# A change to a kernel

A Trainium2 kernel in raw Bass. Each change is traced through the code before it is run; then its result is given, and at the end why.

## The inputs

From the reference program:

~~~python
D_MODEL = 1024
BATCH = 1
SEQ = 256
DEPTH = 1
POOL_WIDTH = D_MODEL // 2
POOL_WINDOWS = (2, 4, 8, 16)
N_POOL_GROUPS = 4
POOL_GROUP = POOL_WIDTH // N_POOL_GROUPS
HEAD_DIM = 64
N_Q_HEADS = (D_MODEL // 2) // HEAD_DIM
N_KV_HEADS = N_Q_HEADS // 4
Q_PER_KV = N_Q_HEADS // N_KV_HEADS
ATTN_WIDTH = N_Q_HEADS * HEAD_DIM
KV_WIDTH = N_KV_HEADS * HEAD_DIM
WINDOW = 128
BLOCK = 128
N_BUCKETS = 32
MAX_DISTANCE = 128
N_EXPERTS = 32
TOP_K = 4
D_FF = D_MODEL
SWIGLU_LIMIT = 7.0
SWIGLU_ALPHA = 1.702
RMS_EPS = 1e-5
IN_WIDTH = POOL_WIDTH + ATTN_WIDTH + 2 * KV_WIDTH + 2 * D_MODEL
SPLITS = (POOL_WIDTH,
          POOL_WIDTH + ATTN_WIDTH,
          POOL_WIDTH + ATTN_WIDTH + KV_WIDTH,
          POOL_WIDTH + ATTN_WIDTH + 2 * KV_WIDTH,
          POOL_WIDTH + ATTN_WIDTH + 2 * KV_WIDTH + D_MODEL)
kernel_name = "hybrid_pool_swa_sink_moe"
_drawn_inputs = setup_inputs
def setup_inputs(seed: int = 0) -> dict:
    key = jax.random.key(seed)
    ks = jax.random.split(key, 20)
    f32 = jnp.float32
    n = lambda k, shape, s: jax.random.normal(k, shape, f32) * s
    return {
        "x": n(ks[0], (BATCH, SEQ, D_MODEL), 1.0),
        "norm1_g": 1.0 + n(ks[1], (DEPTH, D_MODEL), 0.02),
        "w_in": n(ks[2], (DEPTH, D_MODEL, IN_WIDTH), D_MODEL ** -0.5),
        "pool_w": n(ks[3], (DEPTH, N_POOL_GROUPS, POOL_GROUP, POOL_GROUP), POOL_GROUP ** -0.5),
        "pool_scale": 1.0 + n(ks[4], (DEPTH, POOL_WIDTH), 0.02),
        "w_pool_proj": n(ks[5], (DEPTH, POOL_WIDTH, D_MODEL), POOL_WIDTH ** -0.5),
        "sinks": n(ks[6], (DEPTH, N_Q_HEADS), 1.0),
        "w_attn_proj": n(ks[7], (DEPTH, ATTN_WIDTH, D_MODEL), ATTN_WIDTH ** -0.5),
        "w_out": n(ks[8], (DEPTH, D_MODEL, D_MODEL), D_MODEL ** -0.5),
        "norm2_g": 1.0 + n(ks[9], (DEPTH, D_MODEL), 0.02),
        "w_router": n(ks[10], (DEPTH, D_MODEL, N_EXPERTS), D_MODEL ** -0.5),
        "b_router": n(ks[11], (DEPTH, N_EXPERTS), 0.01),
        "w_up": n(ks[12], (DEPTH, N_EXPERTS, D_MODEL, 2 * D_FF), D_MODEL ** -0.5),
        "b_up": n(ks[13], (DEPTH, N_EXPERTS, 2 * D_FF), 0.01),
        "w_down": n(ks[14], (DEPTH, N_EXPERTS, D_FF, D_MODEL), D_FF ** -0.5),
        "b_down": n(ks[15], (DEPTH, N_EXPERTS, D_MODEL), 0.01),
        "rel_bias": n(ks[16], (N_BUCKETS, N_Q_HEADS), 0.5),
        "final_g": 1.0 + n(ks[17], (D_MODEL,), 0.02),
    }
def setup_inputs(seed=0):
    import zlib
    import numpy as np
    out = dict(_drawn_inputs(seed))
    spreads = {}
    factors = {'sinks': 2.829, 'b_up': 8.0, 'b_down': 8.0, 'final_g': 2.871}
    for name, (base, spread) in spreads.items():
        noise = np.random.default_rng([zlib.crc32(name.encode()), seed]).standard_normal(out[name].shape)
        drawn = base * np.exp(spread * noise) if base else spread * noise
        out[name] = __import__('jax').numpy.asarray(drawn.astype(out[name].dtype))
    for name, factor in factors.items():
        out[name] = (out[name] * factor).astype(out[name].dtype)
    return out
~~~

## The kernel

This version passes the check below. Parts that the changes do not touch are left out, as marked.

~~~python
import math
from contextlib import ExitStack
import numpy as np
import concourse.bass as bass
from concourse import mybir
F32 = mybir.dt.float32
I32 = mybir.dt.int32
ALU = mybir.AluOpType
ACT = mybir.ActivationFunctionType
AX = mybir.AxisListType
P = 128
D = 1024
SEQ = 256
TT = SEQ // P
KD = D // P
POOL_WIDTH = 512
POOL_WINDOWS = (2, 4, 8, 16)
NG = len(POOL_WINDOWS)
PAD = max(POOL_WINDOWS)
HEADS, KV_HEADS, HD = 8, 2, 64
ATTN_WIDTH = HEADS * HD
KW = ATTN_WIDTH // P
WINDOW = 128
N_BUCKETS, MAX_DISTANCE = 32, 128
MASKED = -1e30
E, TOP_K = 32, 4
LIMIT, ALPHA, EPS = 7.0, 1.702, 1e-5
SLOTS = P // 2
PASSES = E // 2
ROUNDS = SEQ // SLOTS - 1
LISTED = 16
NJ, CH = 4, 512
CF = CH // 2
UNRANKED = 1024.0
R = 10
SLOT = KD * CH
LANDED = 16
C_U, C_KV, C_Q, C_GP, W_POOL, C_GPA, W_ATTN, C_GA, C_GA2, W_OUT0, W_OUT1 = range(11)
MIXER_LOADS = 11
W_IN_LOAD = [C_U, C_Q, C_KV, C_GP, C_GPA, C_GA, C_GA2]
GATE_POOL_AT = POOL_WIDTH + ATTN_WIDTH + 2 * KV_HEADS * HD
GATE_ATTN_AT = GATE_POOL_AT + D
KK, MH = 4, 2
UP_LOADS = 2 * KK
LOADS = UP_LOADS + 2 * MH
EXPERTS_AT = MIXER_LOADS + 1
ALL_LOADS = EXPERTS_AT + PASSES * LOADS
FIRST, LAST = 0, PASSES - 1
IN_PARTS = ([(FIRST, LOADS - 2), (FIRST, LOADS - 1), (FIRST + 1, 0), (FIRST + 1, 1)]
            + [(LAST, load) for load in range(UP_LOADS - 2, LOADS)])
def in_pairs(g):
    return FIRST + 1 < g < LAST - 2
def up_place(g, kk, e):
    return 4 * (kk // 2) + 2 * e + kk % 2 if in_pairs(g) else 2 * kk + e
def up_row(g, i):
    return 2 * (i // 4) + i % 2 if in_pairs(g) else i // 2
# ... lines 57 to 70 left out
LANDED_AT, LANDED_LOADS = count_landed()
UNITS = ([(f"xT{m}", "act") for m in range(4)]
# ... lines 73 to 83 left out
UNIT = {name: n for n, (name, _) in enumerate(UNITS)}
def t5_bucket(dist):
    max_exact = N_BUCKETS // 2
    d = np.maximum(dist, 1).astype(np.float32)
    large = max_exact + (np.log(d / max_exact) / math.log(MAX_DISTANCE / max_exact)
                         * (N_BUCKETS - max_exact)).astype(np.int32)
    large = np.minimum(large, N_BUCKETS - 1)
    return np.where(dist < max_exact, dist, large).astype(np.int32)
def bucket_map():
    dist = 2 * WINDOW - 1 - np.arange(3 * WINDOW)
    inside = (dist >= 0) & (dist < WINDOW)
    rows = np.zeros((N_BUCKETS + 1, 3 * WINDOW), np.float32)
    rows[t5_bucket(np.clip(dist, 0, None))[inside], np.flatnonzero(inside)] = 1.0
    rows[N_BUCKETS, ~inside] = MASKED
    return rows
def hybrid_block_kernel(nc, x, norm1_g, w_in, pool_w, pool_scale, w_pool_proj, sinks, w_attn_proj,
# ... lines 100 to 104 left out
    skew = nc.dram_tensor("skew", [HEADS, 3 * WINDOW], F32, kind="Internal").ap()
    with ExitStack() as ctx:
        def sb(name, shape, dt=F32):
            return ctx.enter_context(nc.sbuf_tensor(name, shape, dt))
        def sem(name):
            return ctx.enter_context(nc.semaphore(name))
        ring = sb("ring", [P, R, SLOT])
        bank = [ctx.enter_context(nc.psum_tensor(f"bank{i}", [P, CH], F32)) for i in range(8)]
# ... lines 113 to 128 left out
        spreadT = u_buf[:, 4 * P:6 * P]
# ... lines 130 to 136 left out
        y = sb("y", [P, D])
        swi = sb("swi", [P, 3 * CF])
        glu, lin, sig = (swi[:, n * CF:(n + 1) * CF] for n in range(3))
        gateT, gate4 = swi[:, CF:2 * CF], swi[:, 2 * CF:3 * CF].rearrange("p (t j e) -> p t j e", t=TT, j=NJ)
        bmap = swi[0:N_BUCKETS + 1, 0:3 * WINDOW]
        x1sq = [swi[:, i * SEQ:(i + 1) * SEQ].rearrange("p (t s) -> p t s", t=TT) for i in range(2)]
        sq_sum = swi[:, 2 * SEQ:3 * SEQ].rearrange("p (t s) -> p t s", t=TT)
# ... lines 144 to 149 left out
        ones, before = row_buf[:, 0:P], row_buf[:, P:2 * P]
# ... lines 151 to 204 left out
        bup_loaded, bdn_loaded, fin_loaded = sem("bup_loaded"), sem("bdn_loaded"), sem("fin_loaded")
# ... lines 206 to 236 left out
        gate4_ready, gateT_done, gateT_copied = sem("gate4_ready"), sem("gateT_done"), sem("gateT_copied")
        bias_done, bias_added = sem("bias_done"), sem("bias_added")
        y0_copied, y1_copied = sem("y0_copied"), sem("y1_copied")
        ids_ready = sem("ids_ready")
        pick_ready, spread_ready, rows_ready = sem("pick_ready"), sem("spread_ready"), sem("rows_ready")
        gather_done, xg_copied = sem("gather_done"), sem("xg_copied")
        spreadT_done, spreadT_copied = sem("spreadT_done"), sem("spreadT_copied")
        scatter_done = sem("scatter_done")
        added = sem("added")
        scaled_ready, result0_ready, result1_ready = sem("scaled_ready"), sem("result0_ready"), sem("result1_ready")
        def emptied_at(name):
            if name == "rstd_rows":
                return hT_ready, KD
            if name.startswith("outT"):
                return x1T_ready, int(name[4:]) + 5
            if name == "squares":
                return std_ready, 2 * TT
            n = UNIT[name]
            by = UNITS[n][1]
            return emptied[by], sum(b == by for _, b in UNITS[:n + 1])
        def load_at(n):
            return full[n % R], LANDED * (n // R + 1)
        up_banks, down_banks, turn_bank, gather_bank = bank[0:4], bank[4:6], bank[6], bank[7]
        scatter_banks = [bank[6], bank[7], bank[4], bank[5]]
        def gate_bufs(j, last):
            at = y if j % 2 and last else swi
            return [at[:, n * CF:(n + 1) * CF] for n in range(3)]
        def slot_of(load):
            return (EXPERTS_AT + load) % R
        block = ctx.enter_context(nc.Block())
        @block.sync
        def _(sp):
            def load_w_in(n, c):
                wide = min(CH, w_in_d.shape[1] - c * CH)
                sp.dma_start(ring[:, n % R, 0:KD * wide].rearrange("p (k n) -> p k n", k=KD),
                             w_in_d[:, c * CH:c * CH + wide].rearrange("(k p) n -> p k n", p=P)).then_inc(full[n % R], LANDED)
            def load_rows(n, src):
                sp.dma_start(ring[:, n % R, :].rearrange("p (k n) -> p k n", n=D),
                             src.rearrange("(k p) n -> p k n", p=P)).then_inc(full[n % R], LANDED)
            def load_expert(slot, load, pair):
                dst = ring[:, slot, :]
                if load < UP_LOADS:
                    kk, e = load // 2, load % 2
                    src = w_up_d[bass.ds(pair * 2 + e, 1)].rearrange("e (p k) n -> p (e k n)", p=P)
                    sp.dma_start(dst, src[:, kk * SLOT:(kk + 1) * SLOT]).then_inc(full[slot], LANDED)
                else:
                    m, e = (load - UP_LOADS) // 2, load % 2
                    src = w_down_d[bass.ds(pair * 2 + e, 1), m * CH:(m + 1) * CH, :].rearrange("e (p k) n -> p (e k n)", p=P)
                    sp.dma_start(dst, src).then_inc(full[slot], LANDED)
            def load_two(g, i):
                slot, e, kk = slot_of(g * LOADS + i), (i // 2) % 2, 2 * (i // 4)
                src = w_up_d[2 * g + e:2 * g + e + 1].rearrange("e (p k) n -> p (e k n)", p=P)
                sp.dma_start(ring[:, slot:slot + 2, :].rearrange("p s n -> p (s n)"),
                             src[:, kk * SLOT:(kk + 2) * SLOT]).then_inc(full[slot], LANDED)
            def load_half(slot, g, load, h, landed):
                part = slice(h * SLOT // 2, (h + 1) * SLOT // 2)
                e = load % 2
                if load < UP_LOADS:
                    src = w_up_d[2 * g + e:2 * g + e + 1].rearrange("e (p k) n -> p (e k n)", p=P)
                    src = src[:, (load // 2) * SLOT:(load // 2 + 1) * SLOT]
                else:
                    m = (load - UP_LOADS) // 2
                    src = w_down_d[2 * g + e:2 * g + e + 1, m * CH:(m + 1) * CH, :].rearrange("e (p k) n -> p (e k n)", p=P)
                sp.dma_start(ring[:, slot, part], src[:, part]).then_inc(landed, 16)
            def load_tail(n):
                src = w_down_d[2 * LAST:2 * LAST + 2, CH:2 * CH, n * CH:(n + 1) * CH].rearrange("e (p k) n -> p e k n", p=P)
                dst = ring[:, slot_of(LAST * LOADS + LOADS - 2 + n), :].rearrange("p (e k n) -> p e k n", e=2, n=CH)
                parts = [slice(0, 4)] if n == 0 else [slice(0, 2), slice(2, 4)]
                for i, ks in enumerate(parts):
                    for e in range(2):
                        sp.dma_start(dst[:, e, ks, :], src[:, e, ks, :]).then_inc(tail_landed[n + i], 16)
# ... lines 308 to 327 left out
            def wait_freed(g, load):
                back = load - R
                if back < 0:
                    back, g = back + LOADS, g - 1
                m = (back - UP_LOADS) // 2
                kk = up_row(g, back)
                if back >= UP_LOADS:
                    sp.wait_ge(down_done, MH * g + m + 1)
                elif kk == KK - 1:
                    sp.wait_ge(cols_done, NJ * (g + 1))
                else:
                    sp.wait_ge(up_done, (KK - 1) * g + kk + 1)
# ... lines 340 to 444 left out
        def _(act):
# ... lines 446 to 449 left out
            def link(ins):
                steps[0] += 1
                ins.then_inc(act_step, 1)
                act.wait_ge(act_step, steps[0])
# ... lines 454 to 489 left out
            def gate_sigmoid(n):
                u = UNIT[gates[n]]
                act.wait_ge(unit_done, u + 1)
                if n >= 2:
                    act.wait_ge(*emptied_at(gates[n - 2]))
                nc.scalar.activation(swi[:, (n % 2) * CF:(n % 2 + 1) * CF], bank[u % 8][:, 0:SEQ],
                                     ACT.Sigmoid).then_inc(sig_ready, 1)
            for c in range(KD - 1):
                gate_sigmoid(c)
            for i in range(1, 6, 2):
# ... lines 500 to 502 left out
                dst = dst.rearrange("p h k q -> p (h k q)") if i < 4 else dst.rearrange("p h q -> p (h q)")
                nc.scalar.copy(dst, bank[u % 8][:, :]).then_inc(emptied["act"], 1)
            for c in range(KD - 1, 2 * KD):
                gate_sigmoid(c)
# ... lines 507 to 526 left out
            for j in range(NJ):
                act.dma_start(bdn[j * E:(j + 1) * E, :], b_down[0][:, j * CF:(j + 1) * CF]).then_inc(bdn_loaded, 16)
            act.wait_ge(centred, 1)
            nc.scalar.activation(expd, dist_max, ACT.Exp).then_inc(expd_ready, 1)
            link(nc.scalar.activation(warm, eps, ACT.Sigmoid))
            def copy_spreadT(g):
                act.wait_ge(spreadT_done, g + 1)
                nc.scalar.copy(spreadT, down_banks[0][:, 0:SEQ]).then_inc(spreadT_copied, 1)
            def copy_hidT(g, m):
                act.wait_ge(hidT_done, g * MH + (m + 1))
                nc.scalar.copy(hidT[:, 4 * m:4 * m + 4, :].rearrange("p k s -> p (k s)"), turn_bank[:, :]).then_inc(hidT_copied, 1)
            def act_pass(g, first=False, last=False):
                copy_spreadT(g)
                if first:
                    act.wait_ge(gateT_done, 1)
                    nc.scalar.copy(gateT, down_banks[1][:, 0:SEQ]).then_inc(gateT_copied, 1)
                for j in range(NJ):
                    glu, lin, sig = gate_bufs(j, last)
                    act.wait_ge(glu_ready, g * NJ + (j + 1))
                    nc.scalar.activation(sig, glu, ACT.Sigmoid, scale=ALPHA).then_inc(sigmoid_ready, 1)
                for m in range(MH):
                    copy_hidT(g, m)
                act.wait_ge(down0_done, g + 1)
                nc.scalar.copy(y[:, 0:CH], down_banks[0][:, :]).then_inc(y0_copied, 1)
            for g in range(PASSES):
                act_pass(g, first=(g == FIRST), last=(g == LAST))
            act.wait_ge(extra_ready, 1)
            extras = act.value_load(n_extra[0:1, 0:1], min_val=0, max_val=LISTED)
            with act.If(extras > 0):
# ... lines 556 to 560 left out
            for n in range(2):
                for t in range(TT):
                    act.wait_ge(added, (extras + PASSES) * 4 + (2 * n + t - 3))
                    link(nc.scalar.activation(squares[:, t, n * CH:(n + 1) * CH], acc[:, t, n * CH:(n + 1) * CH], ACT.Square,
                                              accum_out=ss_half[:, t, n:n + 1]))
# ... lines 566 to 579 left out
        def _(pe):
            def begin(name):
                n = UNIT[name]
                if n >= 8:
                    pe.wait_ge(*emptied_at(UNITS[n - 8][0]))
                return bank[n % 8]
            def keep_warm(b, n):
                for _ in range(n):
                    nc.tensor.matmul(b[:, 0:P], ident[:, :], ident[:, :], start=True, stop=True)
            pe.wait_ge(consts, 4)
            keep_warm(bank[UNIT["u1"]], 4)
            pe.wait_ge(g1_loaded, 16)
            nc.tensor.matmul(bank[UNIT["u0"]][:, 0:KD], g1_rows, ident[0:KD, 0:KD], start=True, stop=True).then_inc(g1_turned, 1)
            keep_warm(bank[UNIT["u1"]], 4)
            bs = [begin(f"xT{m}") for m in range(4)]
# ... lines 595 to 610 left out
            def chunk(n, wide=CH):
                return ring[:, n % R, 0:KD * wide].rearrange("p (k n) -> p k n", k=KD)
            def project(dst, w, c, rhs, kn):
                for k in range(kn):
                    ins = nc.tensor.matmul(dst, w[:, k, c * P:(c + 1) * P], rhs[:, k, :], start=(k == 0), stop=(k == kn - 1))
                return ins
# ... lines 617 to 662 left out
            def gated(kind, at, w_load, rhs, channels, rhs_ready):
                for c in channels:
                    n = W_IN_LOAD[(at + c * P) // CH]
                    pe.wait_ge(*load_at(n))
                    wide = CH if n != C_GA2 else CH // 2
                    b = begin(f"{kind}{c}")
                    project(b[:, 0:SEQ], chunk(n, wide), (at + c * P) % CH // P, hT, KD)
                    if c == 0:
                        pe.wait_ge(*load_at(w_load))
                        pe.wait_ge(*emptied_at(rhs_ready))
                    w = ring[:, w_load % R, :].rearrange("p (k n) -> p k n", n=D)
                    project(b[:, SEQ:2 * SEQ], w, c, rhs, KW).then_inc(unit_done, 1)
# ... lines 675 to 704 left out
            def out_part(c, k):
                w = ring[:, (W_OUT0 + k // 4) % R, :].rearrange("p (k n) -> p k n", n=D)
                return nc.tensor.matmul(outs[c % 4][:, (c // 4) * SEQ:(c // 4 + 1) * SEQ], w[:, k % 4, c * P:(c + 1) * P], mixedT[:, k, :],
                                        start=(k == 0 and c < 4), stop=(k == KD - 1), skip_group_check=True)
# ... lines 709 to 715 left out
            def logits_part(c):
                pe.wait_ge(x1T_ready, c + 1)
                for t in range(TT):
                    ins = nc.tensor.matmul(logit_bank[:, t * E:(t + 1) * E], x1T[:, c, t * P:(t + 1) * P], w_rt[:, c, :],
                                           start=(c == 0 and t == 0), stop=(c == KD - 1), skip_group_check=True)
                return ins
            def squares_part(src, first):
                for t in range(TT):
                    ins = nc.tensor.matmul(square_bank[:, t:t + 1], src[:, t, :], ones[:, 0:1],
                                           start=(first and t == 0), stop=not first, skip_group_check=True)
                return ins
            def turn_back(j, ks):
                t, half = j % 2, j // 2
                for k in ks:
                    ins = nc.tensor.matmul(bank[UNIT[f"back{j}"] % 8][:, k * P:(k + 1) * P],
                                           x1T[:, 4 * half + k, t * P:(t + 1) * P], deal, start=True, stop=True)
                return ins
# ... lines 733 to 749 left out
            pe.wait_ge(x1sq_ready, KD)
            squares_part(x1sq[1], False).then_inc(unit_done, 1)
            logits_part(KD - 1).then_inc(unit_done, 1)
            turn_back(0, [2, 3]).then_inc(unit_done, 1)
# ... lines 754 to 760 left out
            nc.tensor.matmul(b[:, E:2 * E], ones, chosen[:, 0, :], start=True, stop=False)
            nc.tensor.matmul(b[:, E:2 * E], before, chosen[:, 1, :], start=False, stop=True).then_inc(unit_done, 1)
            b = begin("served")
            nc.tensor.matmul(b[:, 0:E], ones, chosen[:, 0, :], start=True, stop=False)
            nc.tensor.matmul(b[:, 0:E], ones, chosen[:, 1, :], start=False, stop=True).then_inc(unit_done, 1)
            def gather(g, lo, hi, b, done):
                pe.wait_ge(pick_ready, g + 1)
                for k in range(lo, hi):
                    for t in range(TT):
                        ins = nc.tensor.matmul(b[:, (k - lo) * P:(k - lo + 1) * P], x1r[:, t, k * P:(k + 1) * P],
                                               pick[:, t, :], start=(t == 0), stop=(t == TT - 1))
                ins.then_inc(done, 1)
            def turn_spread(g):
                pe.wait_ge(spread_ready, g + 1)
                for t in range(TT):
                    ins = nc.tensor.transpose(down_banks[0][:, t * P:(t + 1) * P], spread[:, t, :], ident[:, :])
                ins.then_inc(spreadT_done, 1)
            def turn_gate():
                pe.wait_ge(gate4_ready, 1)
                for t in range(TT):
                    ins = nc.tensor.transpose(down_banks[1][:, t * P:(t + 1) * P], gate4[:, t].rearrange("p j e -> p (j e)"), ident[:, :])
                ins.then_inc(gateT_done, 1)
            def down_bias(t):
                for j in range(NJ):
                    ins = nc.tensor.matmul(bank[4 + j][:, t * CF:(t + 1) * CF], gateT[j * E:(j + 1) * E, t * P:(t + 1) * P], bdn[j * E:(j + 1) * E, :],
                                           start=True, stop=True)
                ins.then_inc(bias_done, 1)
            def up_bias(g, start=True):
                pe.wait_ge(rows_ready, g + 1)
                for j in range(NJ):
                    nc.tensor.matmul(up_banks[j][:, :], row_buf[j * E:(j + 1) * E, 0:P], bup[j * E:(j + 1) * E, :], start=start,
                                     stop=False, skip_group_check=True)
            def turn_hid(g, m):
                pe.wait_ge(hid_ready, g * NJ + 2 * (m + 1))
                if m >= 1:
                    pe.wait_ge(hidT_copied, g * MH + m)
                for c in range(4):
                    ins = nc.tensor.transpose(turn_bank[:, c * P:(c + 1) * P], hid[:, m * CH + c:(m + 1) * CH:4], ident[:, :])
                ins.then_inc(hidT_done, 1)
            def pe_pass(g, slot_load, following, split=False, first=False, second=False):
                def up(k, j, w):
                    for e in range(2):
                        ins = nc.tensor.matmul(up_banks[j][e * SLOTS:(e + 1) * SLOTS, :], xgT[:, k, e * SLOTS:(e + 1) * SLOTS],
                                               w[e].rearrange("p (k n) -> p k n", k=2)[:, k % 2, j * CH:(j + 1) * CH],
                                               start=(first and k == 0), stop=(k == KD - 1), skip_group_check=True)
                    return ins
                for kk in range(KK):
                    if split and kk == 2:
                        keep_warm(gather_bank, 4)
                    if split and kk == KK - 1 or second and kk == 0:
                        w = [ring[:, slot_of(g * LOADS + 2 * kk + e), :] for e in range(2)]
                    else:
                        w = [slot_load(2 * kk + e) for e in range(2)]
                    if first:
                        if kk == 0:
                            pe.wait_ge(begun_copied, 1)
                        if kk == 1:
                            pe.wait_ge(xg_copied, 1)
                        if kk == 2:
                            pe.wait_ge(bup_loaded, 16 * NJ)
                            up_bias(g, start=False)
                            turn_spread(g)
                            turn_gate()
                            pe.wait_ge(xg_copied, 2)
                        if kk == 3:
                            pe.wait_ge(bdn_loaded, 16 * NJ)
                            pe.wait_ge(spreadT_copied, 1)
                            pe.wait_ge(gateT_copied, 1)
                            for t in range(TT):
                                down_bias(t)
                    elif kk % 2 == 0:
                        pe.wait_ge(xg_copied, g * 2 + (kk // 2 + 1))
                    if not first and kk == 1:
                        pe.wait_ge(added, g * 4)
                        turn_spread(g)
                    if kk < KK - 1:
                        for k in (2 * kk, 2 * kk + 1):
                            if second and kk == 0:
                                pe.wait_ge(second_landed[k], 32)
# ... lines 840 to 849 left out
                                gather(g, 4, 8, gather_bank, gather_done)
                        if not (first and kk <= 1):
                            ins.then_inc(up_done, 1)
                    elif split:
                        for k in (2 * kk, 2 * kk + 1):
                            pe.wait_ge(last_up_landed[k % 2], 32)
                            for j in range(NJ):
# ... lines 857 to 861 left out
                            for k in (2 * kk, 2 * kk + 1):
                                ins = up(k, j, w)
                            ins.then_inc(cols_done, 1)
                if first:
                    pe.wait_ge(bias_added, 2)
                turn_hid(g, 0)
                if following:
# ... lines 869 to 872 left out
                pe.wait_ge(hidT_copied, g * MH + 1)
                pe.wait_ge(spreadT_copied, g + 1)
                def down(k, n, w):
                    for e in range(2):
                        ins = nc.tensor.matmul(down_banks[n][e * SLOTS:(e + 1) * SLOTS, :], hidT[:, k, e * SLOTS:(e + 1) * SLOTS], w[e],
                                               start=(k == 0), stop=(k == KD - 1), skip_group_check=True)
                    return ins
# ... lines 880 to 890 left out
                ins.then_inc(down_done, 1)
                if not split:
                    turn_hid(g, 1)
                if following:
                    pe.wait_ge(xg_copied, g * 2 + 3)
                    gather(g + 1, 4, 8, gather_bank, gather_done)
                pe.wait_ge(hidT_copied, g * MH + 2)
                def scatter(q, parts=1):
                    t, n = q % 2, q // 2
                    for i in range(parts):
                        part = slice(i * CH // parts, (i + 1) * CH // parts)
                        if t == 0:
                            pe.wait_ge(*((y0_copied, g + 1) if n == 0 else (y1_copied, 2 * g + (2 if parts == 1 else i + 1))))
                        ins = nc.tensor.matmul(scatter_banks[q][:, part], spreadT[:, t * P:(t + 1) * P],
                                               y[:, n * CH + part.start:n * CH + part.stop], start=True, stop=True)
                    ins.then_inc(scatter_done, 1)
                if split:
                    last = [ring[:, slot_of(g * LOADS + LOADS - 2 + n), :].rearrange("p (e k n) -> p e k n", e=2, n=CH) for n in range(2)]
                    pe.wait_ge(tail_landed[0], 32)
# ... lines 910 to 913 left out
                    for k in (4, 5):
                        down(k, 1, [last[1][:, e, k % 4, :] for e in range(2)])
                    for q in (0, 1):
                        scatter(q)
                    pe.wait_ge(tail_landed[2], 32)
                    for k in (6, 7):
                        ins = down(k, 1, [last[1][:, e, k % 4, :] for e in range(2)])
                    ins.then_inc(down_done, 1)
                    for q in (2, 3):
                        scatter(q, parts=2)
                else:
                    if first:
                        for h in range(2):
# ... lines 927 to 933 left out
                        ins.then_inc((down0_done, down_done)[n], 1)
                    if following:
                        up_bias(g + 1)
                        pe.wait_ge(xg_copied, g * 2 + 4)
                    for q in range(4):
                        scatter(q)
            pe.wait_ge(*emptied_at("back3"))
            keep_warm(gather_bank, 2)
            gather(0, 0, 2, gather_bank, begun)
            keep_warm(bank[4], 3)
            def main_load(g):
                def slot_load(load):
                    i = up_place(g, load // 2, load % 2) if load < UP_LOADS else load
                    slot, loads = LANDED_AT[g, i]
                    pe.wait_ge(full[slot], LANDED * loads)
                    return ring[:, slot_of(g * LOADS + i), :]
                return slot_load
            for g in range(PASSES):
                pe_pass(g, main_load(g), following=(g < LAST), split=(g == LAST), first=(g == FIRST), second=(g == FIRST + 1))
            pe.wait_ge(extra_ready, 1)
            extras = pe.value_load(n_extra[0:1, 0:1], min_val=0, max_val=LISTED)
            extra_slots = [(ALL_LOADS + load - LOADS) % R for load in range(LOADS)]
            with pe.If(extras > 0):
                with pe.Fori(0, extras) as t:
                    def slot_load(load):
                        slot = extra_slots[load]
                        landed = LANDED_LOADS[slot]
                        pe.wait_ge(full[slot], t * (LANDED * extra_slots.count(slot))
                                   + LANDED * (landed + extra_slots[:load + 1].count(slot)))
                        return ring[:, slot, :]
                    pe.wait_ge(added, (t + PASSES) * 4)
                    gather(t + PASSES, 0, 4, gather_bank, gather_done)
                    gather(t + PASSES, 4, 8, turn_bank, gather_done)
# ... lines 967 to 971 left out
        def _(dve):
            steps = [0]
            def link(ins):
                steps[0] += 1
                ins.then_inc(dve_step, 1)
                dve.wait_ge(dve_step, steps[0])
            def unit(name):
                dve.wait_ge(unit_done, UNIT[name] + 1)
                return bank[UNIT[name] % 8]
            def empties(ins):
                ins.then_inc(emptied["dve"], 1)
            def invert_std(t, first):
                dve.wait_ge(std_ready, first + t + 1)
                nc.vector.reciprocal(rstd[:, t:t + 1], std[:, t:t + 1]).then_inc(rstd_ready, 1)
            dve.wait_ge(g1_turned, 1)
            nc.vector.tensor_copy(g1, bank[UNIT["u0"]][:, 0:KD]).then_inc(g1_ready, 1)
            dve.wait_ge(consts, 4)
            for t in range(TT):
# ... lines 990 to 1049 left out
            def gated(kind, c, n):
                b = unit(f"{kind}{c}")
                dve.wait_ge(sig_ready, n + 1)
                s = swi[:, (n % 2) * CF:(n % 2 + 1) * CF]
                if kind == "gate_pool":
                    empties(nc.vector.tensor_tensor(mixedT[:, c, :], s, b[:, SEQ:2 * SEQ], ALU.mult))
                else:
                    if c >= 1:
                        dve.wait_ge(mixed_ready, c)
                    empties(nc.vector.tensor_tensor(swi[:, 2 * CF:3 * CF], s, b[:, SEQ:2 * SEQ], ALU.mult))
                    dve.wait_ge(*emptied_at(f"{kind}{c}"))
                    nc.vector.tensor_tensor(mixedT[:, c, :], mixedT[:, c, :], swi[:, 2 * CF:3 * CF], ALU.add).then_inc(mixed_ready, 1)
# ... lines 1062 to 1082 left out
            for c in range(KD):
# ... lines 1084 to 1089 left out
                if 1 <= c < KD - 1:
                    dve.wait_ge(x1sq_ready, c + 1)
                    if c >= 2:
                        dve.wait_ge(x1sq_added, c - 1)
                    nc.vector.tensor_tensor(sq_sum, sq_sum, x1sq[c % 2], ALU.add).then_inc(x1sq_added, 1)
            dve.wait_ge(consts, 9)
            b = unit("logits")
# ... lines 1097 to 1116 left out
            link(ins)
            nc.vector.tensor_tensor(chosen, above, equal, ALU.add).then_inc(chosen_ready, 1)
            nc.vector.tensor_tensor(dist_max, logits, top[:, :, 0:1].broadcast_to([P, TT, E]), ALU.subtract).then_inc(centred, 1)
            dve.wait_ge(chosen_ready, 1)
# ... lines 1121 to 1126 left out
            def build_pick(pair):
                ids4 = ids[:, :].unsqueeze(1).unsqueeze(1).broadcast_to([P, TT, 2, SLOTS])
                two = bass.ds(pair * 2, 2)
                nc.vector.tensor_tensor(pick4, ids4, rank[:, :, two].unsqueeze(3).broadcast_to([P, TT, 2, SLOTS]),
                                        ALU.is_equal).then_inc(pick_ready, 1)
            def build_spread(g, pair):
                two = bass.ds(pair * 2, 2)
                dve.wait_ge(pick_ready, g + 1)
                nc.vector.tensor_tensor(spread4, pick4, gate[:, :, two].unsqueeze(3).broadcast_to([P, TT, 2, SLOTS]),
                                        ALU.mult).then_inc(spread_ready, 1)
            def build_rows(pair):
                nc.vector.tensor_copy(rows, ident_e[:, bass.ds(pair * 2, 2)].unsqueeze(2).broadcast_to([P, 2, SLOTS])).then_inc(rows_ready, 1)
            def scale_xg(lo, hi, b):
                return nc.vector.tensor_tensor(xgT[:, lo:hi, :], b[:, 0:(hi - lo) * P].rearrange("p (k s) -> p k s", k=hi - lo),
                                               g2x[:, lo:hi].unsqueeze(2).broadcast_to([P, hi - lo, P]), ALU.mult)
            def copy_xg(g, n, b):
                dve.wait_ge(gather_done, g * 2 + (n + 1))
                scale_xg(4 * n, 4 * n + 4, b).then_inc(xg_copied, 1)
            def add(q):
                t, n = q % 2, q // 2
                nc.vector.tensor_tensor(acc[:, t, n * CH:(n + 1) * CH], acc[:, t, n * CH:(n + 1) * CH],
                                        scatter_banks[q][:, :], ALU.add).then_inc(added, 1)
            def add_bias(t):
                dve.wait_ge(bias_done, TT)
                for j in range(NJ):
                    ins = nc.vector.tensor_tensor(acc[:, t, j * CF:(j + 1) * CF], acc[:, t, j * CF:(j + 1) * CF],
                                                  bank[4 + j][:, t * CF:(t + 1) * CF], ALU.add)
                ins.then_inc(bias_added, 1)
            def prepare(g):
                build_pick(g + 1)
                dve.wait_ge(up_done, KK - 1 if g == FIRST else g * (KK - 1) + 1)
                build_rows(g + 1)
                dve.wait_ge(spreadT_done, g + 1)
                build_spread(g + 1, g + 1)
            def dve_pass(g, following, last=False):
                for j in range(NJ):
                    glu, lin, sig = gate_bufs(j, last)
                    sets = 2 if last else 1
                    dve.wait_ge(cols_done, g * NJ + (j + 1))
                    if j >= sets:
                        dve.wait_ge(hid_ready, g * NJ + (j + 1 - sets))
                    pairs = up_banks[j][:, :].rearrange("p (f two) -> p f two", two=2)
                    nc.vector.tensor_scalar(glu, pairs[:, :, 0], LIMIT, None, ALU.min).then_inc(glu_ready, 1)
                    nc.vector.tensor_scalar(lin, pairs[:, :, 1], -LIMIT, LIMIT, ALU.max, ALU.min).then_inc(lin_ready, 1)
                    dve.wait_ge(lin_ready, g * NJ + (j + 1))
                    nc.vector.scalar_tensor_tensor(lin, lin, 1.0, glu, ALU.add, ALU.mult).then_inc(gated_ready, 1)
                    if last:
                        continue
                    dve.wait_ge(gated_ready, g * NJ + (j + 1))
                    dve.wait_ge(sigmoid_ready, g * NJ + (j + 1))
                    nc.vector.tensor_tensor(hid[:, j * CF:(j + 1) * CF], lin, sig, ALU.mult).then_inc(hid_ready, 1)
                if following:
                    copy_xg(g + 1, 0, gather_bank)
                    copy_xg(g + 1, 1, gather_bank)
                def copy_y1():
                    dve.wait_ge(down_done, g * MH + MH)
                    for i in range(2):
                        part = slice(i * CF, (i + 1) * CF)
                        nc.vector.tensor_copy(y[:, CH + part.start:CH + part.stop], down_banks[1][:, part]).then_inc(y1_copied, 1)
                if not last:
                    copy_y1()
                for q in range(4):
                    if last and q == 2:
                        copy_y1()
                    dve.wait_ge(scatter_done, g * 4 + (q + 1))
                    add(q)
            build_pick(0)
            dve.wait_ge(g2x_loaded, 16)
            empties(nc.vector.tensor_copy(served[:, :], unit("served")[:, 0:E]))
            dve.wait_ge(begun, 1)
            scale_xg(0, 2, gather_bank).then_inc(begun_copied, 1)
            build_rows(0)
            dve.wait_ge(expd_ready, 1)
# ... lines 1200 to 1203 left out
            dve.wait_ge(gates_ready, 1)
            nc.vector.tensor_copy(gate4, gate[:, :, :].unsqueeze(2).broadcast_to([P, TT, NJ, E])).then_inc(gate4_ready, 1)
            dve.wait_ge(gather_done, 1)
            scale_xg(2, 4, turn_bank).then_inc(xg_copied, 1)
            build_spread(0, 0)
            copy_xg(0, 1, gather_bank)
# ... lines 1210 to 1233 left out
            for g in range(PASSES):
                if g < PASSES - 1:
                    prepare(g)
                if g == 0:
                    for t in range(TT):
                        dve.wait_ge(x1_ready, t + 1)
                        add_bias(t)
                dve_pass(g, following=(g < PASSES - 1), last=(g == PASSES - 1))
            with dve.If(extras > 0):
                with dve.Fori(0, extras) as t:
                    pair = dve.value_load(x_pair[0:1, bass.ds(t, 1)], min_val=0, max_val=PASSES - 1)
                    nc.vector.tensor_scalar(ids[:, :], ids0[:, :], x_off[:, bass.ds(t, 1)], None, ALU.add).then_inc(ids_ready, 1)
                    dve.wait_ge(ids_ready, t + 1)
                    build_pick(pair)
# ... lines 1248 to 1260 left out
_INS = ["x", "norm1_g", "w_in", "pool_w", "pool_scale", "w_pool_proj", "sinks", "w_attn_proj", "w_out", "norm2_g",
        "w_router", "b_router", "w_up", "b_up", "w_down", "b_down", "rel_bias", "final_g"]
def kernel(**inputs):
# ... lines 1264 to 1267 left out
    for name in _INS:
        a = np.ascontiguousarray(inputs[name])
        arrays[f"in_{name}"] = a
        args.append(nc.dram_tensor(f"in_{name}", a.shape, mybir.dt.from_np(a.dtype), kind="ExternalInput").ap())
    arrays["in_buckets"] = bucket_map()
    args.append(nc.dram_tensor("in_buckets", arrays["in_buckets"].shape, F32, kind="ExternalInput").ap())
    out = nc.dram_tensor("out", (1, SEQ, D), F32, kind="ExternalOutput").ap()
# ... lines 1275 to 1278 left out
~~~

## The check

Each version is built for the chip and then run in the instruction-level simulator with its race detector on. The run must end, and the outputs must be finite and agree with the reference within bounds. A version can fail by a data race, a semaphore race, a deadlock, NaN or inf, wrong values, a read of memory that it has not written, or a refusal by the build. The simulator fills memory that was never written with NaN and refuses most reads of bytes that still belong to an earlier tile.

## Change 1, to the kernel above

~~~diff
--- before.py
+++ after.py
@@ -35,6 +35,7 @@
 R = 10
 SLOT = KD * CH
 LANDED = 16
+BIAS_PASS = 2
 C_U, C_KV, C_Q, C_GP, W_POOL, C_GPA, W_ATTN, C_GA, C_GA2, W_OUT0, W_OUT1 = range(11)
 MIXER_LOADS = 11
 W_IN_LOAD = [C_U, C_Q, C_KV, C_GP, C_GPA, C_GA, C_GA2]
@@ -137,7 +138,8 @@
         y = sb("y", [P, D])
         swi = sb("swi", [P, 3 * CF])
         glu, lin, sig = (swi[:, n * CF:(n + 1) * CF] for n in range(3))
-        gateT, gate4 = swi[:, CF:2 * CF], swi[:, 2 * CF:3 * CF].rearrange("p (t j e) -> p t j e", t=TT, j=NJ)
+        gate_buf = sb("gate_buf", [P, CF])
+        gateT, gate4 = gate_buf[:, :], gate_buf[:, :].rearrange("p (t j e) -> p t j e", t=TT, j=NJ)
         bmap = swi[0:N_BUCKETS + 1, 0:3 * WINDOW]
         x1sq = [swi[:, i * SEQ:(i + 1) * SEQ].rearrange("p (t s) -> p t s", t=TT) for i in range(2)]
         sq_sum = swi[:, 2 * SEQ:3 * SEQ].rearrange("p (t s) -> p t s", t=TT)
@@ -257,7 +259,8 @@
         def load_at(n):
             return full[n % R], LANDED * (n // R + 1)
         up_banks, down_banks, turn_bank, gather_bank = bank[0:4], bank[4:6], bank[6], bank[7]
-        scatter_banks = [bank[6], bank[7], bank[4], bank[5]]
+        def scatter_bank(q, last):
+            return bank[(6, 7, 4, 5)[q] if last else (6, 4, 5, 7)[q]]
         def gate_bufs(j, last):
             at = y if j % 2 and last else swi
             return [at[:, n * CF:(n + 1) * CF] for n in range(3)]
@@ -535,9 +538,9 @@
             def copy_hidT(g, m):
                 act.wait_ge(hidT_done, g * MH + (m + 1))
                 nc.scalar.copy(hidT[:, 4 * m:4 * m + 4, :].rearrange("p k s -> p (k s)"), turn_bank[:, :]).then_inc(hidT_copied, 1)
-            def act_pass(g, first=False, last=False):
+            def act_pass(g, biased=False, last=False):
                 copy_spreadT(g)
-                if first:
+                if biased:
                     act.wait_ge(gateT_done, 1)
                     nc.scalar.copy(gateT, down_banks[1][:, 0:SEQ]).then_inc(gateT_copied, 1)
                 for j in range(NJ):
@@ -549,7 +552,7 @@
                 act.wait_ge(down0_done, g + 1)
                 nc.scalar.copy(y[:, 0:CH], down_banks[0][:, :]).then_inc(y0_copied, 1)
             for g in range(PASSES):
-                act_pass(g, first=(g == FIRST), last=(g == LAST))
+                act_pass(g, biased=(g == BIAS_PASS), last=(g == LAST))
             act.wait_ge(extra_ready, 1)
             extras = act.value_load(n_extra[0:1, 0:1], min_val=0, max_val=LISTED)
             with act.If(extras > 0):
@@ -797,7 +800,23 @@
                 for c in range(4):
                     ins = nc.tensor.transpose(turn_bank[:, c * P:(c + 1) * P], hid[:, m * CH + c:(m + 1) * CH:4], ident[:, :])
                 ins.then_inc(hidT_done, 1)
-            def pe_pass(g, slot_load, following, split=False, first=False, second=False):
+            def scatter(g, q, last=False, parts=1):
+                t, n = q % 2, q // 2
+                for i in range(parts):
+                    part = slice(i * CH // parts, (i + 1) * CH // parts)
+                    if t == 0:
+                        pe.wait_ge(*((y0_copied, g + 1) if n == 0 else (y1_copied, 2 * g + (2 if parts == 1 else i + 1))))
+                    ins = nc.tensor.matmul(scatter_bank(q, last)[:, part], spreadT[:, t * P:(t + 1) * P],
+                                           y[:, n * CH + part.start:n * CH + part.stop], start=True, stop=True)
+                ins.then_inc(scatter_done, 1)
+            def finish_pass_before(g):
+                pe.wait_ge(xg_copied, g * 2 + 1)
+                gather(g, 4, 8, gather_bank, gather_done)
+                for q in range(4):
+                    if q == 3:
+                        pe.wait_ge(xg_copied, g * 2 + 2)
+                    scatter(g - 1, q)
+            def pe_pass(g, slot_load, following, split=False, first=False, second=False, biased=False, later=False):
                 def up(k, j, w):
                     for e in range(2):
                         ins = nc.tensor.matmul(up_banks[j][e * SLOTS:(e + 1) * SLOTS, :], xgT[:, k, e * SLOTS:(e + 1) * SLOTS],
@@ -820,19 +839,20 @@
                             pe.wait_ge(bup_loaded, 16 * NJ)
                             up_bias(g, start=False)
                             turn_spread(g)
-                            turn_gate()
                             pe.wait_ge(xg_copied, 2)
-                        if kk == 3:
-                            pe.wait_ge(bdn_loaded, 16 * NJ)
-                            pe.wait_ge(spreadT_copied, 1)
-                            pe.wait_ge(gateT_copied, 1)
-                            for t in range(TT):
-                                down_bias(t)
                     elif kk % 2 == 0:
                         pe.wait_ge(xg_copied, g * 2 + (kk // 2 + 1))
-                    if not first and kk == 1:
+                    if not first and kk == 2:
                         pe.wait_ge(added, g * 4)
                         turn_spread(g)
+                    if biased and kk == 2:
+                        turn_gate()
+                    if biased and kk == 3:
+                        pe.wait_ge(bdn_loaded, 16 * NJ)
+                        pe.wait_ge(spreadT_copied, g + 1)
+                        pe.wait_ge(gateT_copied, 1)
+                        for t in range(TT):
+                            down_bias(t)
                     if kk < KK - 1:
                         for k in (2 * kk, 2 * kk + 1):
                             if second and kk == 0:
@@ -850,6 +870,8 @@
                                 gather(g, 4, 8, gather_bank, gather_done)
                         if not (first and kk <= 1):
                             ins.then_inc(up_done, 1)
+                        if later and kk == 0:
+                            finish_pass_before(g)
                     elif split:
                         for k in (2 * kk, 2 * kk + 1):
                             pe.wait_ge(last_up_landed[k % 2], 32)
@@ -862,7 +884,7 @@
                             for k in (2 * kk, 2 * kk + 1):
                                 ins = up(k, j, w)
                             ins.then_inc(cols_done, 1)
-                if first:
+                if biased:
                     pe.wait_ge(bias_added, 2)
                 turn_hid(g, 0)
                 if following:
@@ -891,19 +913,7 @@
                 ins.then_inc(down_done, 1)
                 if not split:
                     turn_hid(g, 1)
-                if following:
-                    pe.wait_ge(xg_copied, g * 2 + 3)
-                    gather(g + 1, 4, 8, gather_bank, gather_done)
                 pe.wait_ge(hidT_copied, g * MH + 2)
-                def scatter(q, parts=1):
-                    t, n = q % 2, q // 2
-                    for i in range(parts):
-                        part = slice(i * CH // parts, (i + 1) * CH // parts)
-                        if t == 0:
-                            pe.wait_ge(*((y0_copied, g + 1) if n == 0 else (y1_copied, 2 * g + (2 if parts == 1 else i + 1))))
-                        ins = nc.tensor.matmul(scatter_banks[q][:, part], spreadT[:, t * P:(t + 1) * P],
-                                               y[:, n * CH + part.start:n * CH + part.stop], start=True, stop=True)
-                    ins.then_inc(scatter_done, 1)
                 if split:
                     last = [ring[:, slot_of(g * LOADS + LOADS - 2 + n), :].rearrange("p (e k n) -> p e k n", e=2, n=CH) for n in range(2)]
                     pe.wait_ge(tail_landed[0], 32)
@@ -914,13 +924,13 @@
                     for k in (4, 5):
                         down(k, 1, [last[1][:, e, k % 4, :] for e in range(2)])
                     for q in (0, 1):
-                        scatter(q)
+                        scatter(g, q, last=True)
                     pe.wait_ge(tail_landed[2], 32)
                     for k in (6, 7):
                         ins = down(k, 1, [last[1][:, e, k % 4, :] for e in range(2)])
                     ins.then_inc(down_done, 1)
                     for q in (2, 3):
-                        scatter(q, parts=2)
+                        scatter(g, q, last=True, parts=2)
                 else:
                     if first:
                         for h in range(2):
@@ -934,9 +944,9 @@
                         ins.then_inc((down0_done, down_done)[n], 1)
                     if following:
                         up_bias(g + 1)
-                        pe.wait_ge(xg_copied, g * 2 + 4)
-                    for q in range(4):
-                        scatter(q)
+                    else:
+                        for q in range(4):
+                            scatter(g, q)
             pe.wait_ge(*emptied_at("back3"))
             keep_warm(gather_bank, 2)
             gather(0, 0, 2, gather_bank, begun)
@@ -949,7 +959,8 @@
                     return ring[:, slot_of(g * LOADS + i), :]
                 return slot_load
             for g in range(PASSES):
-                pe_pass(g, main_load(g), following=(g < LAST), split=(g == LAST), first=(g == FIRST), second=(g == FIRST + 1))
+                pe_pass(g, main_load(g), following=(g < LAST), split=(g == LAST), first=(g == FIRST), second=(g == FIRST + 1),
+                        biased=(g == BIAS_PASS), later=(g > FIRST))
             pe.wait_ge(extra_ready, 1)
             extras = pe.value_load(n_extra[0:1, 0:1], min_val=0, max_val=LISTED)
             extra_slots = [(ALL_LOADS + load - LOADS) % R for load in range(LOADS)]
@@ -1142,10 +1153,10 @@
             def copy_xg(g, n, b):
                 dve.wait_ge(gather_done, g * 2 + (n + 1))
                 scale_xg(4 * n, 4 * n + 4, b).then_inc(xg_copied, 1)
-            def add(q):
+            def add(q, last=False):
                 t, n = q % 2, q // 2
                 nc.vector.tensor_tensor(acc[:, t, n * CH:(n + 1) * CH], acc[:, t, n * CH:(n + 1) * CH],
-                                        scatter_banks[q][:, :], ALU.add).then_inc(added, 1)
+                                        scatter_bank(q, last)[:, :], ALU.add).then_inc(added, 1)
             def add_bias(t):
                 dve.wait_ge(bias_done, TT)
                 for j in range(NJ):
@@ -1177,7 +1188,6 @@
                     nc.vector.tensor_tensor(hid[:, j * CF:(j + 1) * CF], lin, sig, ALU.mult).then_inc(hid_ready, 1)
                 if following:
                     copy_xg(g + 1, 0, gather_bank)
-                    copy_xg(g + 1, 1, gather_bank)
                 def copy_y1():
                     dve.wait_ge(down_done, g * MH + MH)
                     for i in range(2):
@@ -1185,11 +1195,13 @@
                         nc.vector.tensor_copy(y[:, CH + part.start:CH + part.stop], down_banks[1][:, part]).then_inc(y1_copied, 1)
                 if not last:
                     copy_y1()
+                if following:
+                    copy_xg(g + 1, 1, gather_bank)
                 for q in range(4):
                     if last and q == 2:
                         copy_y1()
                     dve.wait_ge(scatter_done, g * 4 + (q + 1))
-                    add(q)
+                    add(q, last)
             build_pick(0)
             dve.wait_ge(g2x_loaded, 16)
             empties(nc.vector.tensor_copy(served[:, :], unit("served")[:, 0:E]))
@@ -1234,9 +1246,11 @@
             for g in range(PASSES):
                 if g < PASSES - 1:
                     prepare(g)
-                if g == 0:
+                if g == FIRST:
                     for t in range(TT):
                         dve.wait_ge(x1_ready, t + 1)
+                if g == BIAS_PASS:
+                    for t in range(TT):
                         add_bias(t)
                 dve_pass(g, following=(g < PASSES - 1), last=(g == PASSES - 1))
             with dve.If(extras > 0):
~~~

### Trace

1. Hunks in order.
   - `BIAS_PASS = 2` is added.
   - `gate_buf` [P, 256] is added (1 KiB per partition). `gateT` and `gate4` move into it from `swi`.
   - `scatter_banks` becomes `scatter_bank(q, last)`: banks 6,4,5,7 normally, 6,7,4,5 for the last pass.
   - `act_pass` copies `gateT` when `biased`.
   - `scatter` is hoisted, and `finish_pass_before` is added.
   - In `pe_pass`, `turn_gate` and `down_bias` move to pass 2. The `added` wait and `turn_spread` move from `kk == 1` to `kk == 2`. `finish_pass_before` runs after `kk == 0`.
   - The second-half gather and four scatters leave the pass end, except for the last pass and extras.
   - DVE: `copy_xg(g + 1, 1)` moves after `copy_y1`, `add` takes `last`, and `add_bias` moves to pass 2.

2. New buffer. `gate4` is written by DVE from `gate`, `gate4_ready` 1. PE transposes it in pass 2 after `pe.wait_ge(gate4_ready, 1)`, and ACT overwrites the same bytes with `gateT` only after `gateT_done` 1. `down_bias` reads after `gateT_copied` 1. No other printed line names `gate_buf`, so the longer life is safe. The full space total cannot be formed; growth is 1 KiB.

3. Does the later gather find its `pick` intact? For g = 1, PE runs `gather(1, 4, 8, ...)` in pass 1 after up `kk = 0`. DVE's `build_pick(2)` is in `prepare(1)`, after `dve_pass(0)`, whose `copy_xg(1, 1)` waits `gather_done` 4. The overwrite follows the gather.

4. Is there a deadlock across the boundary?
   - For g = 1, PE at pass 0's end issues `up_bias(1)` (`rows_ready` 2, built in `prepare(0)`), then up `kk = 0` with `xg_copied` 3.
   - DVE supplies 3 from `copy_xg(1, 0)`, whose gather follows `turn_hid(0, 0)`.
   - `finish_pass_before(1)` issues the gather, reaching `gather_done` 4. Scatter q0 needs `y0_copied` 1 (ACT, end of pass 0). Scatter q2 needs `y1_copied` 2, which DVE gives before `copy_xg(1, 1)`.
   - Scatter q3 needs `xg_copied` 4, then DVE adds q0..q3, `added` 4. PE's `kk = 2` waits `added` 4.
   - Pass 8 repeats this with 17, 18 and `added` 32. No cycle appears.

5. `spreadT` and `y` under delayed scatters. `copy_spreadT(g)` waits `spreadT_done` g + 1, whose transpose follows scatter g - 1 on PE. ACT writes `y` half 0 after `down0_done` g + 1, and DVE half 1 after `down_done`, both later PE instructions. In pass 15 `y` also serves `gate_bufs`, but those writes follow `cols_done`, after `kk = 3`. The Trainium skill's TensorE page states that matmuls complete in program order, so these increments cover the earlier scatter reads.

6. Banks at the scatter, g = 15, previous pass 14.
   - q0 in bank 6: `hidT_copied` 30 was waited at pass 14's end.
   - q1 in bank 4: `y0_copied` 15 covers ACT's read.
   - q2 in bank 5: `y1_copied` 30 covers DVE's read.
   - q3 in bank 7: `pe.wait_ge(xg_copied, g * 2 + 2)` = 32 covers DVE's read of the gather.
   All four entries are ordered.

7. Exits from those banks: which PE write comes next in each, and is it behind `added`?
   - Bank 4: `turn_spread` at `kk = 2`, directly after `pe.wait_ge(added, g * 4)`.
   - Bank 5: down n = 1, or `turn_gate` in pass 2, later than that wait.
   - Bank 6: `turn_hid`, later.
   - Bank 7: the next gather after `turn_hid(g, 0)`, later. One more writer exists for the last pass: `if split and kk == 2: keep_warm(gather_bank, 4)`.

8. Is that `keep_warm` behind the wait in pass 15? It is the first statement of the `kk == 2` trip. Before the change, `pe.wait_ge(added, g * 4)` stood in the `kk == 1` trip, so `added` 60 was already met. Now `if not first and kk == 2: pe.wait_ge(added, g * 4)` comes lower in the same trip. PE order in pass 15 is:
   - up `kk = 0`, gather, scatter(14, 0..3), the last writing bank 7 and raising `scatter_done` to 60;
   - the `kk = 1` trip: `slot_load` waits on `full`, then up matmuls;
   - `kk = 2`: `keep_warm` writes `bank[7][:, 0:128]` with `start=True`;
   - then `slot_load`, `xg_copied` 32, and only then `added` 60.
   DVE's `add(3)` for pass 14 waits `scatter_done` 60 and reads all 512 columns of bank 7.

9. Does another wait order `add(3)` before `keep_warm`? `xg_copied` 32 precedes all four adds on DVE. The `full` waits come from SP, whose printed release waits are `up_done`, `cols_done` and `down_done`, all raised by PE. `count_landed` is left out, but it only chooses slot and load number. Lines 840 to 849 of `pe_pass` are left out; what is printed after them is the first pass's gather. Nothing printed carries `added` to PE before `keep_warm`. A DVE PSUM read and a PE write of one bank are left unordered, the same-bank pair for which the PSUM page of the Trainium skill requires a guard.

10. Would the values also be wrong? In likely timing four adds finish during the sixteen 512-column matmuls of `kk = 1`, so the sums may come out right, but timing is not an ordering.

11. Pass 2's bias. `turn_gate` follows `added` 8. `down_bias` writes banks 4 to 7 after `spreadT_copied` 3, `gateT_copied` 1 and `added` 8. DVE runs `add_bias` after `prepare(2)`, which needs `spreadT_done` 3 and `up_done` 7, both already issued. PE waits `bias_added` 2 before `turn_hid(2, 0)`. The row groups of `down_bias` go to separate banks. `acc` is seeded behind the kept `x1_ready` waits. This part closes.

12. Extras. The non-following branch scatters in the same pass with banks 6,4,5,7. Bank 7's gather was consumed before `xg_copied` 2g + 2, waited at `kk = 2`, and `added` is waited before the loop body's gathers. The DVE loop body is partly left out.

13. Weighing: deadlock, stale pick and bank entry all close. The one open place is pass 15, where `keep_warm(gather_bank, 4)` now sits ahead of the `added` wait while `add(3)` of pass 14 reads bank 7. It is unordered on every schedule, so the race detector should report it; overwritten values would be a secondary effect. The forecast is a data race.

Verdict before the run: it fails with a data race (chance of passing: 8 in 100).

### Result

The version failed with a data race.

~~~text
PsumBankConflict: PSUM bank conflict (core 0): PE WRITE(bank7) and the earlier DVE READ(bank7) both use PSUM bank 7, partitions 0-31, and nothing orders them: the earlier instruction is DVE instruction #556 and engine PE is only synchronized with DVE instructions through #552.
Prior Instruction I-5698 : DVE TensorTensor wait:S[scatter_done]>=60 out=[dt.float32@acc_set+1536:[[2048, 128], [1, 512]]] in=[dt.float32@acc_set+1536:[[2048, 128], [1, 512]], dt.float32@bank7_set:[[512, 128], [1, 512]]] op=AluOpType.add  update:S[added]++1
Current Instruction I-4214 :  PE Matmult out=[dt.float32@bank7_set:[[512, 128], [1, 128]]] in=[dt.float32@ident_set:[[128, 128], [1, 128]], dt.float32@ident_set:[[128, 128], [1, 128]]] start_tensor_calc=True stop_tensor_calc=True tile_size=(128, 128) tile_position=(0, 0) 
~~~

## Trying a fix

Steps 8 and 9 found this: DVE #556 is `add(3)` of pass 14 (`scatter_done` 60, all 512 columns of bank 7), and the PE write is pass 15's `keep_warm(gather_bank, 4)`, synchronized only through #552. It needs `added` 60 first.

~~~diff
--- before.py
+++ after.py
@@ -826,4 +826,5 @@
                 for kk in range(KK):
                     if split and kk == 2:
+                        pe.wait_ge(added, g * 4)
                         keep_warm(gather_bank, 4)
                     if split and kk == KK - 1 or second and kk == 0:
~~~

The wait for `added` 60 puts all four adds of pass 14 before the first `keep_warm` write. No deadlock follows: PE has already issued the four scatters that feed them, and the lower wait asks for the same count. Bank 7 is next written by `keep_warm(gather_bank, 5)` and later by the last pass's scatter, both behind the same wait. A fault in the rest of pass 15, or in left-out lines after it, could still show, so a small risk remains. Chance of passing: 92 in 100.

The patched version passed the check.

The run confirms that awaiting `added` 60 ahead of `keep_warm` removes the race in the simulator; the patched version was not run on a chip. The patch cures the fault: `add(3)` is the fourth add, so no smaller count would cover its read. It gives up an overlap of pass 15's dummy matmuls with those adds and leaves the lower wait redundant there. The change is otherwise kept, and no further place to mend shows.

## Why change 1 failed

The rule that decides the case is that two engines on one PSUM bank and quadrant must be ordered. It comes from the PSUM page of the Trainium skill and agrees with the message. In the first kernel the `added` wait in the `kk == 1` trip protected the dummy matmuls. By that page an overlap raises an error and can corrupt reads, so a chip is exposed when the timing overlaps (not run).

The trace in hindsight. The forecast was right. Steps 7 to 9 decided it: step 7 listed the extra writer, step 8 set it before the wait, and step 9 showed that no other printed wait covers the adds. Step 7's list of next writers misses `down_bias`, which in pass 2 writes banks 6 and 7 before `turn_hid` and the next gather; step 11 places it behind `added` 8, so the slip hid no fault. Recounted: 14 * 4 + 4 = 60, 15 * 2 + 2 = 32, and sixteen matmuls in the `kk == 1` trip.

The patched version's pass shows, for the simulator and this check's inputs only, that the delayed gather and scatters, the bias in pass 2 and `gate_buf` hold together; no run tested each alone. Step 9 leaned on left-out lines 840 to 849, and the message bears its conclusion out. Step 10's timing was a guess and stays untested. Step 12 rests partly on a left-out loop body.

To carry over. When a semaphore wait moves later in an engine's program, within a loop trip or to a later one, check every instruction that now precedes it, dummy warm-up matmuls into a shared PSUM bank included, against the accesses that the wait used to cover.
